# A change to a kernel

A Trainium2 kernel in raw Bass. Each change is traced through the code before it is run; then its result is given, and at the end why.

## The inputs

From the reference program:

~~~python
D_MODEL = 1024
BATCH = 1
SEQ = 512
DEPTH = 2
N_A_LAYERS = DEPTH // 2
N_B_LAYERS = DEPTH - N_A_LAYERS
SSM_GROUP = 16
SSM_GROUPS = D_MODEL // SSM_GROUP
SSM_STATE = 64
SSM_CHUNK = 128
DT_MIN = 1e-3
DT_MAX = 1e-1
HEAD_DIM = 64
N_HEADS = D_MODEL // HEAD_DIM
N_KV_HEADS = N_HEADS // 4
GQA_GROUP = N_HEADS // N_KV_HEADS
WINDOW = 128
ATTN_BLOCK = 128
ROPE_THETA = 500000.0
ROT_DIM = HEAD_DIM // 4
D_FF = 4 * D_MODEL
PLE_DIM = 256
RMS_EPS = 1e-6
NEG_INF = -1e30
RET_HEADS = 8
RET_DK = 64
RET_DV = 128
RET_CHUNK = 128
CONV_W = 1024
CONV_K = 3
MLA_HEADS = 8
MLA_NOPE = 128
MLA_ROPE = 64
MLA_DV = 128
Q_LORA = 384
KV_LORA = 256
ROPE_BASE = 10000.0
EPS = 1e-6
N_EVEN = (DEPTH + 1) // 2
N_ODD = DEPTH // 2
RET_QK = RET_HEADS * RET_DK
RET_V = RET_HEADS * RET_DV
EVEN_SPLITS = (RET_QK, RET_QK, RET_V, RET_V, CONV_W, CONV_W, CONV_W, CONV_W)
EVEN_IN = sum(EVEN_SPLITS)
EVEN_MIX = RET_V + CONV_W
MLA_QK = MLA_NOPE + MLA_ROPE
MLA_V = MLA_HEADS * MLA_DV
def setup_inputs(seed=0):
    out = dict(first_inputs(seed))
    for name, value in second_inputs(seed + 1).items():
        if name != "x":
            out[name + "_2"] = value
    return out
def setup_inputs(seed=0):
    import zlib
    import numpy as np
    out = dict(_drawn_inputs(seed))
    spreads = {}
    factors = {'norm_mix': 3.442,
     'ssm_lambda_re': 8.0,
     'kv_norm': 5.161,
     'attn_sinks': 3.323,
     'norm_ple': 8.0,
     'post_norm_2': 2.852,
     'even_conv_b_2': 8.0,
     'ret_gn_2': 5.016,
     'q_a_norm_2': 8.0,
     'kv_a_norm_2': 4.708}
    for name, (base, spread) in spreads.items():
        noise = np.random.default_rng([zlib.crc32(name.encode()), seed]).standard_normal(out[name].shape)
        drawn = base * np.exp(spread * noise) if base else spread * noise
        out[name] = __import__('jax').numpy.asarray(drawn.astype(out[name].dtype))
    for name, factor in factors.items():
        out[name] = (out[name] * factor).astype(out[name].dtype)
    return out
~~~

## The kernel

This version passes the check below. Parts that the changes do not touch are left out, as marked.

~~~python
from contextlib import ExitStack
import numpy as np
import concourse.bass as bass
from concourse import mybir
F32 = mybir.dt.float32
FR = mybir.dt.float32r
I32 = mybir.dt.int32
ALU = mybir.AluOpType
ACT = mybir.ActivationFunctionType
AX_X = mybir.AxisListType.X
P = 128
TOK = 512
D = 1024
KT = D // P
# ... lines 15 to 17 left out
EPS = 1e-6
NEG = -1e30
GR, GH, NST = 64, 16, 64
ST = P // GH
NC = TOK // ST
# ... lines 23 to 27 left out
HD, NKV, GQA, WIN = 64, 4, 4, 128
# ... lines 29 to 32 left out
RING = 4
# ... lines 34 to 45 left out
S0, SEG0, OUT0, NSTR, SEGS = {}, {}, {}, {}, {}
_s = _g = _o = 0
for _name, _n, _k in PHASES:
    S0[_name], SEG0[_name], OUT0[_name], NSTR[_name], SEGS[_name] = _s, _g, _o, _n, _k
# ... lines 50 to 52 left out
XT = {}
# ... lines 54 to 57 left out
    XT[_name] = _x
# ... lines 59 to 79 left out
class Chain:
# ... lines 81 to 84 left out
    def link(self, ins):
        ins.then_inc(self.sem, 1)
        self.n += 1
        self.eng.wait_ge(self.sem, self.now())
    def each(self, i, per):
        self.at, self.first = (i, per), self.n
# ... lines 91 to 93 left out
def program(nc, a):
    with ExitStack() as top:
# ... lines 96 to 99 left out
        ps = top.enter_context(nc.psum_tensor("ps", [P, 8, 512], F32))
        NRM, SX, SY, SZ = 4, 5, 6, 7
# ... lines 102 to 141 left out
        with ExitStack() as p0:
            X = {"P": tuple(area(p0, "P" + part, [P, 2, TOK], FR) for part in "hl")}
# ... lines 144 to 148 left out
        sq = area(main, "sq", [P, TOK])
        acc = area(main, "acc", [P, TOK])
        std = area(main, "std", [P, TOK])
        rstd = area(main, "rstd", [P, TOK])
        cols = area(main, "cols", [P, 64])
# ... lines 154 to 156 left out
        with ExitStack() as st:
# ... lines 158 to 170 left out
            with ExitStack() as st2:
# ... lines 172 to 174 left out
                sgr = area(st2, "sgr", [P, KT, TOK])
                cu = area(st2, "cu", [P, TOK + 2])
                cy = area(st2, "cy", [P, TOK])
# ... lines 178 to 201 left out
        lo_ready = sem("lo_ready")
        seg_done = sem("seg_done")
        evac = sem("evac")
        x_hi = sem("x_hi")
        x_lo = sem("x_lo")
        to_act = sem("to_act")
        to_dve = sem("to_dve")
        ssq_ready = sem("ssq_ready")
        sq_used = sem("sq_used")
        sq_made = sem("sq_made")
        nrm_ps = sem("nrm_ps")
        nrm_std = sem("nrm_std")
# ... lines 214 to 233 left out
        rk_ps, rs_ps, rk_sb, rs_sb, rkv_ps, rpv, r_ps, r_out = (
            sem(n) for n in ("rk_ps", "rs_ps", "rk_sb", "rs_sb", "rkv_ps", "rpv", "r_ps", "r_out"))
        def C(name):
            return cst[:, CC[name]]
        def gain(name, m):
            return gp[:, GC[name].start + m:GC[name].start + m + 1]
        eps = C("eps")
# ... lines 241 to 243 left out
        MSCALE = float(MN + MR) ** -0.5
        LAT_K = {"qb": 3, "kvb": 2}
        p_raw = tab[:, M8 - 16:M8, :].rearrange("p (k a) c -> p k (a c)", k=2)
        squares = (sq, cy)
# ... lines 248 to 267 left out
            for t in lags:
                eng.dma_start(T[GH * (ST - 1 - t):P, half, GH * t:GH * (t + 1), :], kst[0:GH * (t + 1), half, :, :]).then_inc(toep[half], 16)
        def out_place(sl):
            return (G if sl // 2 % 2 == 0 else E)[:, sl % 2, :, :]
        def output_matrices(eng, ch, sl, scratch):
            gs = slice(sl * SG, (sl + 1) * SG)
            return matrices(eng, ch, out_place(sl).rearrange("p g n -> p (g n)"), scratch, pwr, pwi, 1, by_group(bC[:, 0, :]), by_group(bC[:, 1, :]), gs, ALU.subtract)
# ... lines 275 to 281 stand in the diff
        def _(sp):
            sp.dma_start(lam[:, :, :], a["lam"]).then_inc(in_lam, 16)
            sp.dma_start(cst[:, :], a["cst"]).then_inc(in_cst, 16)
            sp.dma_start(gp[:, :], a["gp"]).then_inc(in_cst, 16)
            sp.dma_start(bB[:, :, :], a["bc"][:, 0:2, :]).then_inc(in_bc, 16)
            sp.dma_start(u[:, :, :], a["xch"]).then_inc(in_x, 16)
            sp.dma_start(gch[:, :], a["gch"]).then_inc(in_d, 16)
# ... lines 289 to 311 left out
            def next_strip(i, r):
                sp.wait_ge(lo_ready, RING * i + (r - RING + 1))
# ... lines 314 to 318 left out
            sp.wait_ge(seg_done, SEG0["glu"])
# ... lines 320 to 330 left out
        def _(pool):
            nc.gpsimd.memset(T[:, :, :, :], 0.0).then_inc(t_zero, 1)
            def low_strip(i, r):
                pool.wait_ge(hi_ready, RING * i + r + 1)
                for part in range(4):
                    cc = slice(part * D // 4, (part + 1) * D // 4)
                    last = nc.gpsimd.tensor_tensor(wlo[:, r, cc], raw[:, r, cc], whi[:, r, cc].bitcast(F32), ALU.subtract)
                last.then_inc(lo_ready, 1)
            low_strip(0, 0)
            for k in range(2):
                pool.wait_ge(x_hi, XT["p0"] + k + 1)
                nc.gpsimd.tensor_tensor(X["P"][1][:, k, :], p_raw[:, k, :], X["P"][0][:, k, :].bitcast(F32), ALU.subtract).then_inc(x_lo, 1)
# ... lines 343 to 348 left out
        def _(act):
            ch = Chain(act, act_ch)
            got = [0]
            nrm = [0]
            xs = [0]
            def split_strip(t, seg, slot=None, turn=None):
                if slot is None:
                    slot, turn = t % RING, t // RING + 1
                act.wait_ge(raw_in[slot], 16 * turn)
                if not isinstance(seg, int) or seg > 0:
                    act.wait_ge(seg_done, seg)
                nc.scalar.activation(whi[:, slot, :], raw[:, slot, :], ACT.Copy).then_inc(hi_ready, 1)
            def ahead(name, l):
                t = S0[name] + l + LEAD
                if t < NS:
                    split_strip(t, SEG0[name] + SEGS[name] * l)
            def ahead_loop(name, i, j):
                t = S0[name] + j + LEAD
                split_strip(None, SEG0[name] + SEGS[name] * j + SEGS[name] * RING * i, t % RING, t // RING + 1 + i)
            def answer(ins):
                ins.then_inc(to_dve, 1)
            def asked():
                got[0] += 1
                act.wait_ge(to_act, got[0])
            def high(dst, m, src, scale=None):
                if scale is None:
                    nc.scalar.activation(X[dst][0][:, m, :], src, ACT.Copy).then_inc(x_hi, 1)
# ... lines 376 to 385 stand in the diff
            act.wait_ge(in_cst, 32)
            nc.scalar.activation(tab[:, 5, :], tab[:, 1, :], ACT.Exp)
            nc.scalar.activation(tab[:, 6, :], tab[:, 4, :], ACT.Sin)
            ch.link(nc.scalar.activation(tab[:, 7, :], tab[:, 4, :], ACT.Abs))
            nc.scalar.activation(tab[:, 8, :], tab[:, 7, :], ACT.Sin, bias=C("halfpi"), scale=-1.0).then_inc(tabs, 1)
            act.wait_ge(in_x, 16)
            nc.scalar.activation(S[:, :, :], u[:, :, :], ACT.Square).then_inc(sq_x, 1)
            act.wait_ge(sq_x, 1)
            act.wait_ge(in_d, 48)
            for g in range(GR):
                last = nc.scalar.activation(u[:, g, :], u[:, g, :], ACT.Copy, scale=gch[:, g:g + 1])
            last.then_inc(u_gain, 1)
            def rotations(q):
                gs = slice(q * GQ, (q + 1) * GQ)
                act.wait_ge(turns, q + 1)
                nc.scalar.activation(Wsn[:, gs, :], Wc[:, gs, :], ACT.Sin, scale=C("turn"))
                ch.link(nc.scalar.activation(Wc[:, gs, :], Wc[:, gs, :], ACT.Abs))
                nc.scalar.activation(Wc[:, gs, :], Wc[:, gs, :], ACT.Sin, bias=C("halfpi"), scale=-2 * PI_IN).then_inc(w_ready, 1)
# ... lines 404 to 406 left out
            nc.scalar.activation(ssum[:, 1, :], ssum[:, 0, :], ACT.Sqrt, bias=eps, scale=1.0 / D).then_inc(std_x, 1)
            for sl in range(NSL):
# ... lines 409 to 420 left out
                nc.scalar.copy(vsb[:, :], ps[:, SX, :]).then_inc(v_sb, 1)
# ... lines 422 to 438 left out
            def feature_highs(pair):
                act.wait_ge(yt_ps, pair + 1)
                nc.scalar.activation(X["B"][0][:, 2 * pair:2 * pair + 2, :].rearrange("p m (c t) -> p m c t", t=ST), features, ACT.Copy).then_inc(x_hi, 2)
# ... lines 442 to 456 left out
            ahead("proj0", 0)
            ahead("proj0", 1)
            feature_highs(3)
            asked()
            ch.link(nc.scalar.activation(rcos[:, :], rsin[:, :], ACT.Abs))
            nc.scalar.activation(rsin[:, :], rsin[:, :], ACT.Sin)
            answer(nc.scalar.activation(rcos[:, :], rcos[:, :], ACT.Sin, bias=C("halfpi"), scale=-1.0))
            for m in range(KT):
                ahead("glu", 2 * m)
                ahead("glu", 2 * m + 1)
                o = OUT0["glu"] + 2 * m
                act.wait_ge(seg_done, SEG0["glu"] + 2 * m + 1)
                answer(nc.scalar.activation(sg[:, :], ps[:, o % RING, :], ACT.Sigmoid))
                asked()
                high("A", m, h[:, m, :], gain("mlp0", m))
                answer(nc.scalar.activation(sq[:, :], h[:, m, :], ACT.Square))
            def mlp(layer):
                root(D)
                for kind, c in (("up", 0), ("up", 1), ("down", 0), ("up", 2), ("down", 1), ("up", 3), ("down", 2), ("down", 3)):
                    name = f"{kind}{layer}_{c}"
                    if kind == "up":
                        dst = X[HIDDEN[layer][c % 2]][0]
                        with act.Fori(0, 8 // RING) as i:
                            for j in range(RING):
                                ahead_loop(name, i, j)
                                act.wait_ge(evac, OUT0[name] + RING * i + j + 1)
# ... lines 483 to 489 left out
                    else:
                        for m in range(KT):
                            ahead(name, m)
                            act.wait_ge(evac, OUT0[name] + m + 1)
                            high("B", m, h[:, m, :], gain(f"ple{layer}", m))
                            answer(nc.scalar.activation(sq[:, :], h[:, m, :], ACT.Square))
            def gate(layer):
                ahead(f"gate{layer}", 0)
                root(D)
                for m in range(KT):
                    act.wait_ge(evac, OUT0[f"gate{layer}"] + m + 1)
# ... lines 501 to 506 stand in the diff
                        high("C", m, h[:, m, :], gain("mix1", m))
                    else:
                        high("C", m, h[:, m, :], finpre[:, m:m + 1])
                        nc.scalar.activation(cy[:, :], h[:, m, :], ACT.Square, scale=gain("fin", m))
                    answer(nc.scalar.activation(sq[:, :], h[:, m, :], ACT.Square))
            mlp(0)
            gate(0)
            act.wait_ge(seg_done, SEG0["kv"])
            act.wait_ge(x_lo, XT["kvq"] + 16)
# ... lines 516 to 522 stand in the diff
            for j in range(2):
                act.wait_ge(vt_ps, j + 1)
                nc.scalar.copy(v1[:, :, j * P:(j + 1) * P], ps[:, NRM, :].rearrange("p (n d) -> p n d", n=NB)).then_inc(vt_done, 1)
            act.dma_start(sq[:, :], a["p"][1, :, 0, :]).then_inc(in_p, 16)
            act.dma_start(acc[:, :], a["p"][1, :, 1, :]).then_inc(in_p, 16)
            def exp1(un):
                b, q0 = un // 2 % 2, 16 * (un % SLOTS)
                sink = gain("sink", un // 4 * 2 + b)
                asked()
                for n in range(2):
                    nc.scalar.activation(sm1[:, un % SLOTS, n, :], sm1[:, un % SLOTS, n, :], ACT.Exp, bias=cols[:, q0 + 4 + n:q0 + 5 + n],
                                         scale=float(HD) ** -0.5, accum_out=cols[:, q0 + 6 + n:q0 + 7 + n])
                answer(nc.scalar.activation(cols[:, q0 + 8:q0 + 10], cols[:, q0 + 4:q0 + 6], ACT.Exp, bias=sink))
            exp1(0)
            exp1(1)
            for un in range(U1):
# ... lines 539 to 542 left out
                if un % 4 == 1 and un > 4:
                    m = un // 4 - 1
                    act.wait_ge(o_ps, m + 1)
                    high("A", m, ps[:, SX + m % 2, :])
                if un % 4 == 2 and un // 4 + 2 < NSTR["q"]:
                    ahead("q", un // 4 + 2)
            act.wait_ge(o_ps, KT)
            high("A", KT - 1, ps[:, SX + (KT - 1) % 2, :])
            act.wait_ge(in_p, 48)
            for k in range(2):
                high("C", k, (sq, acc)[k][:, :])
            for m in range(KT):
                ahead("wo", m)
                act.wait_ge(evac, OUT0["wo"] + m + 1)
                high("B", m, h[:, m, :], gain("mlp1", m))
                answer(nc.scalar.activation(sq[:, :], h[:, m, :], ACT.Square))
            for l in range(2):
                ahead("proj1", l)
# ... lines 561 to 572 stand in the diff
                act.wait_ge(vt_ps, n + 1)
                nc.scalar.copy(dst[:, :, m * P:(m + 1) * P], ps[:, bank, :].rearrange("p (n d) -> p n d", n=NB)).then_inc(vt_done, 1)
            for m in range(8):
                ahead("even", 8 + m)
                if m:
                    value(2 + m - 1, v2, m - 1)
            value(2 + 7, v2, 7)
            for m in range(8):
                ahead("even", 16 + m)
                act.wait_ge(evac, E0 + 16 + m + 1)
                nc.scalar.activation(sgr[:, m, :], ev[:, m % 2, :], ACT.Silu).then_inc(silu_done, 1)
            def head_squares(hh):
                act.wait_ge(r_ps, hh + 1)
                nc.scalar.activation(sq[:, :], ps[:, (SZ, SY)[hh % 2], :], ACT.Square).then_inc(ssq_ready, 1)
            for t in range(8):
                jp = t // 2
                ahead("even", 24 + 4 * t)
                if t % 2:
                    head_squares(2 * jp)
                ahead("even", 24 + 4 * t + 1)
                if t % 2:
                    root(P)
                    head_squares(2 * jp + 1)
                ahead("even", 24 + 4 * t + 2)
                asked()
                answer(nc.scalar.activation(cy[:, :], cu[:, 0:TOK], ACT.Identity, bias=gain("cb", t), scale=gain("cw", t)))
                if t % 2:
                    act.wait_ge(r_out, 2 * jp + 1)
                    root(P)
                ahead("even", 24 + 4 * t + 3)
                act.wait_ge(evac, E0 + 24 + 4 * t + 4)
                answer(nc.scalar.activation(sg[:, :], ev[:, 0, :], ACT.Silu))
                asked()
                high("A", t, cy[:, :])
            act.wait_ge(seg_done, SEG0["eout"])
            for hh in range(RH):
                act.wait_ge(r_out, hh + 1)
                high("C", hh, sgr[:, hh, :])
            def post(name):
                for m in range(KT):
                    for l in ((2 * m, 2 * m + 1) if name == "eout" else (m,)):
                        ahead(name, l)
                    act.wait_ge(evac, OUT0[name] + m + 1)
                    answer(nc.scalar.activation(sq[:, :], (ybuf if name == "eout" else ybuf3)[:, m, :], ACT.Square))
# ... lines 617 to 622 stand in the diff
                if m >= 2:
                    act.wait_ge(sq_used, m - 1)
# ... lines 625 to 631 stand in the diff
                high("L", m, kn[:, m, :], gain("qa", m) if m < 3 else gain("kva", m - 3))
                answer(nc.scalar.activation(sq[:, :], kn[:, m, :], ACT.Square))
                if m == 2:
                    root(QL)
            for l in range(NSTR["qb"]):
                ahead("qb", l)
            root(KL)
            for l in range(NSTR["kvb"]):
                ahead("kvb", l)
            for m in range(8):
                value(10 + m, v3, m, (SZ, NRM)[m % 2])
            def exp3(un):
                n, q0 = (un % NB + 1) * P, 8 * (un % SLOTS)
                asked()
                answer(nc.scalar.activation(sm3[:, un % SLOTS, 0:n], sm3[:, un % SLOTS, 0:n], ACT.Exp, bias=cols[:, q0 + 1:q0 + 2],
                                            scale=MSCALE, accum_out=cols[:, q0 + 2:q0 + 3]))
            def gates(m):
                act.wait_ge(evac, OUT0["mgate"] + m + 1)
# ... lines 650 to 652 left out
            for un in range(U3):
# ... lines 654 to 660 left out
                if un % NB == 1 and un > NB:
                    act.wait_ge(o_out, un // NB)
                    high("C", un // NB - 1, sg[:, :])
                if un % NB == 2:
                    ahead("mgate", un // NB)
            gates(MH - 1)
            act.wait_ge(o_out, MH)
            high("C", MH - 1, sg[:, :])
            post("oout")
            assert xs[0] == XT["oo"] + 8
        @block.tensor
        def _(pe):
            nrm = [0]
            def product(slot, k, bank, xh, xl, first, last):
                w = slice(k * P, (k + 1) * P)
                out = ps[:, bank, :]
                nc.tensor.matmul(out, whi[:, slot, w], xh, start=first, stop=False)
                nc.tensor.matmul(out, whi[:, slot, w], xl, start=False, stop=False)
                return nc.tensor.matmul(out, wlo[:, slot, w], xh, start=False, stop=last)
            def short_strip(name, l, per, k_tiles, x, xt, x0=0, banks=None):
                slot = (S0[name] + l) % RING
                pe.wait_ge(lo_ready, S0[name] + l + 1)
                for q in range(per):
                    o = OUT0[name] + per * l + q
                    bank = o % RING if banks is None else banks[q]
                    if o >= RING:
                        pe.wait_ge(evac, o - RING + 1)
                    for k in range(k_tiles):
                        pe.wait_ge(x_lo, xt + x0 + k + 1)
                        last = product(slot, q * k_tiles + k, bank, X[x][0][:, x0 + k, :], X[x][1][:, x0 + k, :], k == 0, k == k_tiles - 1)
                    last.then_inc(seg_done, 1)
# ... lines 692 to 707 left out
            for sl in range(NSL):
# ... lines 709 to 718 left out
                for g in range(SG):
                    last = nc.tensor.matmul(ps[:, SX, g * NC:(g + 1) * NC], ET[:, g, :], u[:, sl * SG + g, :], start=True, stop=True)
# ... lines 721 to 742 left out
            def features_of(pair):
                pe.wait_ge(yg_ready, 2 * pair + 2)
                if pair:
                    pe.wait_ge(x_lo, XT["y"] + 2 * pair)
                for t in range(ST):
                    last = nc.tensor.transpose(ps[:, SY + t // 4, t % 4 * P:(t % 4 + 1) * P], yt[:, pair % 2, t, :, :].rearrange("p g h -> p (g h)"), C("ident"))
# ... lines 749 to 757 left out
            short_strip("proj0", 0, 4, 2, "P", XT["p0"], banks=(0, 1, NRM, SX))
            features_of(3)
            def strip(name, l, j, x, xt, step=1, each=None):
                slot, bank = (S0[name] + j) % RING, (OUT0[name] + j) % RING
                pe.wait_ge(lo_ready, S0[name] + l + 1)
                pe.wait_ge(evac, OUT0[name] + l - RING + 1)
                for k in range(KT):
                    if j == 0:
                        pe.wait_ge(x_lo, xt + step * k + 1)
                    last = product(slot, k, bank, X[x][0][:, k, :], X[x][1][:, k, :], k == 0, k == KT - 1)
# ... lines 768 to 773 stand in the diff
                    pe.wait_ge(lo_ready, S0[name] + l + 1)
                    pe.wait_ge(evac, OUT0[name] + l)
                for k in (2 * part, 2 * part + 1):
                    last = product(slot, k, NRM, X[x][0][:, k, :], X[x][1][:, k, :], k == 0, k == KT - 1)
                if part == 3:
                    last.then_inc(seg_done, 1)
            def add_squares(k):
                pe.wait_ge(sq_made, k + 1)
                last = nc.tensor.matmul(ps[:, NRM, :], C("ones"), squares[k % 2][:, :], start=(k == 0), stop=(k == KT - 1))
                last.then_inc(sq_used if k < KT - 1 else nrm_ps, 1)
            def strips(name, x, xt, step=1, n=8, between=None):
                if between is None:
                    with pe.Fori(0, n // RING) as i:
                        for j in range(RING):
                            strip(name, RING * i + j, j, x, xt, step)
                else:
                    for l in range(n):
                        strip(name, l, l, x, xt, step)
                        if l == 0:
                            between()
            def norm(src=None, bank=NRM):
                nrm[0] += 1
                pe.wait_ge(ssq_ready, nrm[0])
                nc.tensor.matmul(ps[:, bank, :], C("ones"), acc[:, :] if src is None else src, start=True, stop=True).then_inc(nrm_ps, 1)
            def mlp(layer):
                for kind, c in (("up", 0), ("up", 1), ("down", 0), ("up", 2), ("down", 1), ("up", 3), ("down", 2), ("down", 3)):
                    if kind == "up":
                        strips(f"up{layer}_{c}", MLP_IN[layer], XT[f"mlp{layer}"], between=None if c else norm)
                    else:
                        strips(f"down{layer}_{c}", HIDDEN[layer][c % 2], XT[f"hid{layer}_{c}"])
                strips(f"gate{layer}", "B", XT[f"gate{layer}"], between=norm)
            def partners(n, perm, src, bank):
                nc.tensor.matmul(ps[:, bank, :], C(perm), src, start=True, stop=True).then_inc(rope_ps, 1)
            def transposes(src, bank, n=NB):
                for k in range(n):
                    last = nc.tensor.transpose(ps[:, bank, k * P:(k + 1) * P], src[:, k * P:(k + 1) * P], C("ident"))
                return last
# ... lines 811 to 817 stand in the diff
            partners(1, "perm1", kv1[:, 1, :], SY)
            for j in range(2):
                if j:
                    pe.wait_ge(vt_done, j)
                transposes(kv1[:, 2 + j, :], NRM).then_inc(vt_ps, 1)
            partners(2, "perm1", q1[:, 0, :], SZ)
            pe.wait_ge(vt_done, 2)
            for part in range(4):
                strip_part("q", 1, part, "C")
# ... lines 827 to 836 left out
            def values1(un):
# ... lines 838 to 842 left out
                if un % 4 == 0 and m >= 2:
                    pe.wait_ge(x_lo, XT["o"] + m - 1)
                for k in range(2):
                    n = un % 2 * 2 + k
                    for kb in range(2):
# ... lines 848 to 850 left out
                        last = nc.tensor.matmul(ps[r, SX + m % 2, n * P:(n + 1) * P], v, pt1[:, un % 2, (2 * k + kb) * P:(2 * k + kb + 1) * P],
# ... lines 852 to 856 left out
            for un in range(U1):
                m = un // 4
                if m + 2 < KT:
                    strip_part("q", m + 2, un % 4, "C")
                if un % 4 == 0 and m + 1 < KT:
                    pe.wait_ge(rope_done, 3 + m)
                    pe.wait_ge(evac, OUT0["q"] + m + 2)
# ... lines 864 to 869 left out
                for k in range(4):
                    last = nc.tensor.transpose(ps[:, 2 + un % 2, k * P:(k + 1) * P], sm1[:, un % SLOTS, k // 2, k % 2 * P:(k % 2 + 1) * P], C("ident"))
                last.then_inc(pt_ps, 1)
                if un:
                    values1(un - 1)
            values1(U1 - 1)
            strips("wo", "A", XT["o"])
            for l in range(2):
                short_strip("proj1", l, 4, 2, "C", XT["p1"])
# ... lines 879 to 889 stand in the diff
                    pe.wait_ge(rope_done, 10 + m - 1)
                partners(10 + m, "perm2", (q2 if m < 4 else k2)[:, m % 4, :], SX + m % 2)
                if m:
                    pe.wait_ge(evac, OUT0["even"] + 8 + m)
                    if m > 1:
                        pe.wait_ge(vt_done, 2 + m - 1)
                    transposes(ev[:, (m - 1) % 2, :], SZ).then_inc(vt_ps, 1)
            pe.wait_ge(evac, OUT0["even"] + 16)
            pe.wait_ge(vt_done, 2 + 7)
            transposes(ev[:, 1, :], SZ).then_inc(vt_ps, 1)
            with pe.Fori(0, 8 // RING) as i:
                for j in range(RING):
                    strip("even", 16 + RING * i + j, 16 + j, "C", XT["even"])
            pe.wait_ge(rope_done, 18)
            pe.wait_ge(vt_done, 10)
            def ret_scores(jp):
# ... lines 906 to 908 left out
                transposes(k2[:, jp, :], SX).then_inc(rk_ps, 1)
# ... lines 910 to 915 left out
            def ret_keys_values(jp):
                pe.wait_ge(rk_sb, jp + 1)
                for n in range(NB - 1):
                    for b in range(2):
                        hh = 2 * jp + b
                        last = nc.tensor.matmul(ps[64 * b:64 * b + 64, SX, n * P:(n + 1) * P], k2[:, jp, n * P + 64 * b:n * P + 64 * b + 64],
                                                v2[:, n, hh * P:(hh + 1) * P], start=True, stop=True)
                last.then_inc(rkv_ps, 1)
            def ret_out(jp, b):
# ... lines 925 to 927 left out
                for n in range(NB):
                    cc = slice(n * P, (n + 1) * P)
                    last = nc.tensor.matmul(ps[:, (SZ, SY)[b], cc], v2[:, n, hh * P:(hh + 1) * P], ev[:, 1, cc], start=True, stop=(n == 0))
                    if n:
                        last = nc.tensor.matmul(ps[:, (SZ, SY)[b], cc], acc[r, cc], q2[r, jp, cc], start=False, stop=True)
                last.then_inc(r_ps, 1)
            for l in range(32):
                even(24 + l)
# ... lines 936 to 942 left out
                elif l % 8 == 4:
                    norm(sq[:, :])
                    ret_out(jp, 1)
                elif l % 8 == 5:
                    norm(sq[:, :])
            with pe.Fori(0, 2) as i:
                for j in range(8):
                    slot, bank = (S0["eout"] + j) % RING, (OUT0["eout"] + j // 2) % RING
                    pe.wait_ge(lo_ready, S0["eout"] + j + 1 + 8 * i)
                    if j % 2 == 0:
                        pe.wait_ge(evac, OUT0["eout"] + j // 2 - RING + 1 + 4 * i)
                    x, xt = ("A", XT["conv"]) if j % 2 == 0 else ("C", XT["ret"])
                    for k in range(KT):
                        if j < 2:
                            pe.wait_ge(x_lo, xt + k + 1)
# ... lines 958 to 970 stand in the diff
            for l in range(NSTR["kvb"]):
                short_strip("kvb", l, 4, 2, "L", XT["lat"], 3)
                pe.wait_ge(evac, OUT0["kvb"])
                if l >= 2:
                    pe.wait_ge(rope_done, 18 + l)
                partners(19 + l, "perm2", qr[:, l, :], SX + l % 2)
            for m in range(8):
                pe.wait_ge(evac, OUT0["kvb"] + 8 + m + 1)
# ... lines 979 to 982 left out
                transposes(sm3[:, m % SLOTS, :], (SZ, NRM)[m % 2]).then_inc(vt_ps, 1)
            pe.wait_ge(evac, OUT0["mgate"])
# ... lines 985 to 992 left out
            def values3(un):
# ... lines 994 to 997 left out
                for kb in range(n + 1):
                    last = nc.tensor.matmul(ps[:, SX + hh % 2, n * P:(n + 1) * P], v3[:, kb, hh * P:(hh + 1) * P], ev[:, un % 2, kb * P:(kb + 1) * P],
# ... lines 1000 to 1005 left out
            for un in range(U3):
                strip_part("mgate", un // 4, un % 4, "A")
# ... lines 1008 to 1016 left out
            strips("oout", "C", XT["oo"])
            norm()
        @block.vector
        def _(dve):
            ch = Chain(dve, dve_ch)
            V = nc.vector
            asks, given, nrm = [0], [0], [0]
            xs = [XT["y"]]
# ... lines 1025 to 1093 left out
            V.tensor_scalar(bC[:, 0, :], bC[:, 0, :], C("sgn"), None, ALU.mult).then_inc(c_ready, 1)
            def gc(x):
                return x.rearrange("p (g c) -> p g c", g=SG)
            def scan(sl):
# ... lines 1098 to 1105 left out
                V.tensor_tensor_scan(z2[:, :], dec[:, :, :].rearrange("p g c -> p (g c)"), z1[:, :], 0.0, ALU.mult, ALU.add).then_inc(z_ready, 1)
# ... lines 1107 to 1114 left out
            def inputs(sl):
# ... lines 1116 to 1121 left out
                matrices(V, ch, E[:, sl % 2, :, :].rearrange("p g n -> p (g n)"), bt[:, :], pEr, sEi, 0, b1, b2, gs, ALU.add).then_inc(e_ready, 1)
# ... lines 1123 to 1132 left out
            V.tensor_reduce(ssum[:, 0, :], ps[:, NRM, :].rearrange("p (g c) -> p c g", c=NC), AX_X, ALU.add).then_inc(ss_x, 1)
# ... lines 1134 to 1142 left out
            for sl in range(NSL):
                if sl in (NSL // 2, NSL - 1):
                    b = int(sl == NSL - 1)
                    dve.wait_ge(k_out, b + 1)
                    V.tensor_tensor(kst[0:GH, b, :, :], kst[0:GH, b, :, :], skip[:, b, :, :], ALU.add).then_inc(kst_ready, 1)
# ... lines 1148 to 1153 left out
            def ask(ins):
                ins.then_inc(to_act, 1)
                asks[0] += 1
# ... lines 1157 to 1159 left out
            def out_ready(name, o, ends=1):
                dve.wait_ge(seg_done, SEG0[name] + ends * (o + 1))
            def bank(name, o):
                return ps[:, (OUT0[name] + o) % RING, :]
            def low(dst, m, src, g=None):
# ... lines 1165 to 1167 left out
                if g is None:
                    V.tensor_tensor(lo, src, hi, ALU.subtract).then_inc(x_lo, 1)
                else:
                    V.scalar_tensor_tensor(lo, src, g, hi, ALU.mult, ALU.subtract).then_inc(x_lo, 1)
            adds = [0]
            def start_sum():
                V.memset(acc[:, :], 0.0).then_inc(acc_add, 1)
                adds[0] += 1
            def add_square(last):
                dve.wait_ge(acc_add, adds[0])
                V.tensor_tensor(acc[:, :], acc[:, :], sq[:, :], ALU.add).then_inc(ssq_ready if last else acc_add, 1)
                adds[0] += not last
            def root(dst=rstd):
                nrm[0] += 1
                dve.wait_ge(nrm_std, nrm[0])
                ch.link(V.reciprocal(dst[:, :], std[:, :]))
            def scaled(name, o, dst, ends=1, at=None, by=None):
                out_ready(name, o, ends)
                V.tensor_tensor(dst, bank(name, o) if at is None else ps[:, at, :], (rstd if by is None else by)[:, :], ALU.mult).then_inc(evac, 1)
            def rotate(n, src, dst, part_bank, cos, sin, s1, s2):
# ... lines 1188 to 1190 left out
                V.tensor_tensor(dst, s1, s2, ALU.add).then_inc(rope_done, 1)
            def feature_lows(pair):
                xs[0] += 2
                dve.wait_ge(x_hi, xs[0])
                for m in (2 * pair, 2 * pair + 1):
                    V.tensor_tensor(by_token(X["B"][1][:, m, :]), features[:, m % 2, :, :], by_token(X["B"][0][:, m, :].bitcast(F32)), ALU.subtract).then_inc(x_lo, 1)
            for sl in range(2, 6):
                outputs(sl)
            dve.wait_ge(x_lo, XT["p0"] + 2)
# ... lines 1200 to 1205 left out
            for m in range(4):
                out_ready("proj0", m)
                V.tensor_copy(ple[:, m, :], ps[:, (0, 1, NRM, SX)[m], :]).then_inc(evac, 1)
            feature_lows(3)
            for m in range(4, KT):
                out_ready("proj0", m)
                V.tensor_copy(ple[:, m, :], bank("proj0", m)).then_inc(evac, 1)
            dve.wait_ge(in_pos, 16)
            ch.link(V.tensor_copy(rsin[:, :], rcos[:, :].bitcast(I32)))
            ch.link(V.tensor_scalar(rsin[:, :], rsin[:, :], C("inv"), None, ALU.mult))
            reduce_angle(rsin[:, :], rcos[:, :])
            ask(V.tensor_scalar(rsin[:, :], rsin[:, :], -PI_IN, PI_IN, ALU.max, ALU.min))
            answered()
            start_sum()
            for m in range(KT + 1):
                if m == 0:
                    dve.wait_ge(in_h, 32)
                if m:
                    low("A", m - 1, h[:, m - 1, :], gain("mlp0", m - 1))
                    answered()
                    add_square(m == KT)
                if m < KT:
                    answered()
                    out_ready("glu", 2 * m + 1)
                    V.tensor_tensor(ev[:, 0, :], bank("glu", 2 * m + 1), sg[:, :], ALU.mult).then_inc(evac, 2)
                if m < KT:
                    dve.wait_ge(evac, OUT0["glu"] + 2 * m + 2)
                    ask(V.tensor_tensor(h[:, m, :], h[:, m, :], ev[:, 0, :], ALU.add))
                    dve.wait_ge(to_act, asks[0])
            def mlp(layer):
                root()
                for kind, c in (("up", 0), ("up", 1), ("down", 0), ("up", 2), ("down", 1), ("up", 3), ("down", 2), ("down", 3)):
                    name = f"{kind}{layer}_{c}"
                    if kind == "up":
                        x = X[HIDDEN[layer][c % 2]]
                        with dve.Fori(0, 8 // RING) as i:
                            for j in range(RING):
                                o = RING * i + j
                                dve.wait_ge(seg_done, SEG0[name] + o + 1)
                                V.scalar_tensor_tensor(ev[:, 0, :], bank(name, j), 0.0, rstd[:, :], ALU.max, ALU.mult).then_inc(evac, 1)
                                dve.wait_ge(x_hi, xs[0] + o + 1)
                                V.tensor_tensor(x[1][:, o, :], sg[:, :], x[0][:, o, :].bitcast(F32), ALU.subtract).then_inc(x_lo, 1)
                        xs[0] += 8
                    elif c < CHUNKS - 1:
                        with dve.Fori(0, 8 // RING) as i:
                            for j in range(RING):
                                o = RING * i + j
                                dve.wait_ge(seg_done, SEG0[name] + o + 1)
                                V.tensor_tensor(h[:, o, :], bank(name, j), h[:, o, :], ALU.add).then_inc(evac, 1)
                    else:
                        dve.wait_ge(evac, OUT0[name])
                        start_sum()
                        for m in range(KT):
                            out_ready(name, m)
                            V.tensor_tensor(h[:, m, :], bank(name, m), h[:, m, :], ALU.add).then_inc(evac, 1)
                            dve.wait_ge(evac, OUT0[name] + m + 1)
                            low("B", m, h[:, m, :], gain(f"ple{layer}", m))
                            answered()
                            add_square(m == KT - 1)
# ... lines 1265 to 1270 stand in the diff
                if layer == 1:
                    ch.link(V.memset(acc2, 0.0))
                def finish(m):
                    if layer == 0:
                        low("A", m, h[:, m, :], gain("kvn", m))
                        low("C", m, h[:, m, :], gain("mix1", m))
                        answered()
                        add_square(m == KT - 1)
                    else:
# ... lines 1280 to 1290 stand in the diff
                    if m:
                        finish(m - 1)
                    if m < KT:
                        answered()
                        ch.link(V.tensor_tensor(ev[:, 1, :], sg[:, :], ple[:, m, :], ALU.mult))
                        ask(V.tensor_tensor(h[:, m, :], h[:, m, :], ev[:, 1, :], ALU.add))
                        dve.wait_ge(to_act, asks[0])
            mlp(0)
            gate(0)
            root()
            dve.wait_ge(seg_done, SEG0["kv"])
            V.memset(k1[:, :, 0:P], 0.0)
            for o in range(4):
                scaled("kv", o, kv1[:, o, :])
            scaled("q", 0, q1[:, 0, :])
            dve.wait_ge(evac, OUT0["q"] + 1)
            dve.wait_ge(in_a1, 32)
            rc, rs = rope1[:, 0, :], rope1[:, 1, :]
            for j in range(2):
                rotate(j, kv1[:, j, :], k1[:, j, P:], ps[:, SX + j, :], rc, rs, ev[:, 0, :], ev[:, 1, :])
# ... lines 1311 to 1313 left out
            def masked_max(un):
                q0 = 16 * (un % SLOTS)
                mx, mm, ng = cols[:, q0:q0 + 2], cols[:, q0 + 2:q0 + 4], cols[:, q0 + 4:q0 + 6]
                msk = msk1[:, 0:2, :] if un % 2 == 0 else msk1[:, 1:3, :]
                dve.wait_ge(sc_ps, un + 1)
                V.tensor_tensor(sm1[:, un % SLOTS, :, :], ps[:, un % 2, :].rearrange("p (n k) -> p n k", n=2), msk, ALU.add).then_inc(sc_out, 1)
# ... lines 1320 to 1322 left out
                ask(V.tensor_scalar(ng, mm, -1.0, None, ALU.mult))
            def normed(un):
                q0 = 16 * (un % SLOTS)
                rsum, es, dn, rc_ = (cols[:, q0 + k:q0 + k + 2] for k in (6, 8, 10, 12))
                answered()
                ch.link(V.tensor_tensor(dn, rsum, es, ALU.add))
                ch.link(V.reciprocal(rc_, dn))
# ... lines 1330 to 1332 left out
            scaled("q", 1, q1[:, 1, :], at=NRM)
            masked_max(0)
            masked_max(1)
            for un in range(U1):
# ... lines 1337 to 1344 left out
                if un % 4 == 2 and un > 4:
                    low("A", un // 4 - 1, ps[:, SX + (un // 4 - 1) % 2, :])
                if un % 4 == 3 and un // 4 + 2 < KT:
                    scaled("q", un // 4 + 2, q1[:, un // 4 + 2, :], at=NRM)
            low("A", KT - 1, ps[:, SX + (KT - 1) % 2, :])
            dve.wait_ge(in_p, 48)
            for k in range(2):
                low("C", k, (sq, acc)[k][:, :])
            dve.wait_ge(x_lo, xs[0])
            start_sum()
            for m in range(KT):
                out_ready("wo", m)
                V.tensor_tensor(h[:, m, :], bank("wo", m), h[:, m, :], ALU.add).then_inc(evac, 1)
                dve.wait_ge(evac, OUT0["wo"] + m + 1)
                low("B", m, h[:, m, :], gain("mlp1", m))
                answered()
                add_square(m == KT - 1)
            for o in range(8):
                out_ready("proj1", o)
                V.tensor_copy(ple[:, o, :], bank("proj1", o)).then_inc(evac, 1)
            mlp(1)
# ... lines 1366 to 1380 stand in the diff
            V.memset(cu[:, 0:2], 0.0)
            for m in range(8):
                if m >= 2:
                    dve.wait_ge(vt_ps, 2 + m - 1)
                scaled("even", 8 + m, ev[:, m % 2, :])
                qk = (q2 if m < 4 else k2)[:, m % 4, :]
                if m == 0:
                    dve.wait_ge(evac, OUT0["even"] + 8)
                rotate(10 + m, qk, qk, ps[:, SX + m % 2, :], rcos[:, :], rsin[:, :], acc[:, :], cy[:, :])
                dve.wait_ge(rope_done, 10 + m + 1)
            for m in range(8):
# ... lines 1392 to 1395 left out
                scaled("even", 16 + m, ev[:, m % 2, :])
            dve.wait_ge(silu_done, 8)
            E0 = OUT0["even"]
# ... lines 1399 to 1406 left out
            def decayed(jp):
                dve.wait_ge(rk_ps, jp + 1)
                dve.wait_ge(rs_ps, 2 * jp + 2)
                for b in range(2):
                    cc = slice(64 * b, 64 * b + 64)
                    last = V.tensor_scalar(by_chunk(k2[:, jp, :])[:, :, cc], by_chunk(ps[:, SX, :])[:, :, cc],
# ... lines 1413 to 1416 left out
            def states(jp):
                dve.wait_ge(rkv_ps, jp + 1)
                ch.link(V.tensor_copy(acc[:, P:2 * P], ps[:, SX, 0:P]))
                gam = cst[:, CC["gam"].start + jp:CC["gam"].start + jp + 1]
                for n in range(2, NB):
                    last = V.scalar_tensor_tensor(acc[:, n * P:(n + 1) * P], acc[:, (n - 1) * P:n * P], gam,
                                                  ps[:, SX, (n - 1) * P:n * P], ALU.mult, ALU.add)
# ... lines 1424 to 1426 left out
            def head_out(jp, b):
                hh = 2 * jp + b
                nrm[0] += 1
                dve.wait_ge(nrm_std, nrm[0])
                ch.link(V.reciprocal(std[:, :], std[:, :]))
                ch.link(V.tensor_tensor(std[:, :], ps[:, (SZ, SY)[b], :], std[:, :], ALU.mult))
                V.scalar_tensor_tensor(sgr[:, hh, :], std[:, :], gain("gn", hh), sgr[:, hh, :], ALU.mult, ALU.mult).then_inc(r_out, 1)
            for k in range(8):
                o, jp = 24 + 4 * k, k // 2
                scaled("even", o, cu[:, 2:])
                scaled("even", o + 1, ev[:, 0, :])
                dve.wait_ge(evac, E0 + o + 2)
# ... lines 1439 to 1463 left out
            def post(name, buf, g, ends):
                start_sum()
                for m in range(KT):
                    out_ready(name, m, ends)
                    V.tensor_copy(buf[:, m, :], bank(name, m)).then_inc(evac, 1)
# ... lines 1469 to 1490 left out
            for m in range(5):
# ... lines 1492 to 1504 left out
                if m == 2:
                    dve.wait_ge(nrm_ps, nrm[0] + 1)
# ... lines 1507 to 1512 left out
            dve.wait_ge(x_lo, xs[0])
# ... lines 1514 to 1524 left out
            dve.wait_ge(evac, OUT0["mgate"])
            dve.wait_ge(vt_ps, 18)
            dve.wait_ge(in_cm, 16)
            def masked_max3(un):
                n, q0 = (un % NB + 1) * P, 8 * (un % SLOTS)
                dve.wait_ge(sc_ps, U1 + un + 1)
                V.tensor_tensor(sm3[:, un % SLOTS, 0:n], ps[:, un % 2, 0:n], cm[:, TOK - n:TOK], ALU.add).then_inc(sc_out, 1)
# ... lines 1532 to 1534 left out
            def normed3(un):
# ... lines 1536 to 1538 left out
                V.tensor_scalar(sm3[:, un % SLOTS, 0:n], sm3[:, un % SLOTS, 0:n], cols[:, q0 + 3:q0 + 4], None, ALU.mult).then_inc(p_ready, 1)
            def gated(hh):
                dve.wait_ge(o_ps, KT + hh + 1)
                dve.wait_ge(silu_done, 8 + hh + 1)
                V.tensor_tensor(sg[:, :], ps[:, SX + hh % 2, :], sg3[:, hh, :], ALU.mult).then_inc(o_out, 1)
# ... lines 1544 to 1612 left out
def layouts(v):
# ... lines 1614 to 1641 left out
    def cols(x):
# ... lines 1643 to 1649 left out
    xt = x.reshape(NC, ST, GR, GH)[:, ::-1]
# ... lines 1651 to 1676 left out
~~~

## The check

Each version is built for the chip and then run in the instruction-level simulator with its race detector on. The run must end, and the outputs must be finite and agree with the reference within bounds. A version can fail by a data race, a semaphore race, a deadlock, NaN or inf, wrong values, a read of memory that it has not written, or a refusal by the build. The simulator fills memory that was never written with NaN and refuses most reads of bytes that still belong to an earlier tile.

## Change 1, to the kernel above

~~~diff
--- before.py
+++ after.py
@@ -275,7 +275,7 @@
         features = ps[:, SY:SZ + 1, :].rearrange("p b (t s c) -> p s c (b t)", t=ST // 2, s=2)
         def by_token(x):
             return x.rearrange("p (c t) -> p c t", t=ST)
-        finpre = cols[:, 0:KT]
+        finpre, eps2 = cols[:, 0:KT], cols[:, KT:KT + 1]
         acc2 = cu[:, 2:]
         block = top.enter_context(nc.Block())
         @block.sync
@@ -376,10 +376,10 @@
                 else:
                     nc.scalar.activation(X[dst][0][:, m, :], src, ACT.Copy, scale=scale).then_inc(x_hi, 1)
                 xs[0] += 1
-            def root(n):
+            def root(n, bias=eps):
                 nrm[0] += 1
                 act.wait_ge(nrm_ps, nrm[0])
-                nc.scalar.activation(std[:, :], ps[:, NRM, :], ACT.Sqrt, bias=eps, scale=1.0 / n).then_inc(nrm_std, 1)
+                nc.scalar.activation(std[:, :], ps[:, NRM, :], ACT.Sqrt, bias=bias, scale=1.0 / n).then_inc(nrm_std, 1)
             act.wait_ge(in_lam, 16)
             nc.scalar.activation(tab[:, 0, :], lam[:, 2, :], ACT.Exp).then_inc(tabs, 1)
             act.wait_ge(ang, 1)
@@ -501,6 +501,8 @@
                     answer(nc.scalar.activation(sg[:, :], ev[:, 0, :], ACT.Sigmoid))
                     if m + 1 < KT:
                         ahead(f"gate{layer}", m + 1)
+                    else:
+                        ahead(("kv", "even")[layer], 0)
                     asked()
                     if layer == 0:
                         high("A", m, h[:, m, :], gain("kvn", m))
@@ -516,7 +518,7 @@
             act.dma_start(rope1[:, :, :], a["rope1"]).then_inc(in_a1, 16)
             act.dma_start(msk1[:, :, :], a["msk1"]).then_inc(in_a1, 16)
             root(D)
-            for l in range(NSTR["kv"]):
+            for l in range(1, NSTR["kv"]):
                 ahead("kv", l)
             for l in range(2):
                 ahead("q", l)
@@ -561,12 +563,11 @@
             mlp(1)
             gate(1)
             E0 = OUT0["even"]
-            for l in range(2):
-                ahead("even", l)
-            root(D)
+            ahead("even", 1)
+            root(D, eps2)
             nrm[0] += 1
-            asked()
-            nc.scalar.activation(std[:, :], sq[:, :], ACT.Sqrt, bias=eps, scale=1.0 / D).then_inc(nrm_std, 1)
+            act.wait_ge(nrm_ps, nrm[0])
+            nc.scalar.activation(sq[:, :], ps[:, SX, :], ACT.Sqrt, bias=eps, scale=1.0 / D).then_inc(nrm_std, 1)
             for l in range(2, 8):
                 ahead("even", l)
             def value(n, dst, m, bank=SZ):
@@ -617,6 +618,7 @@
                 root(D)
             post("eout")
             act.dma_start(cm[:, :], a["cm"]).then_inc(in_cm, 16)
+            ahead("odd", 0)
             for m in range(KT):
                 asked()
                 high("A", m, h[:, m, :], gain("pre1", m))
@@ -625,7 +627,6 @@
                 nc.scalar.activation(squares[m % 2][:, :], h[:, m, :], ACT.Square).then_inc(sq_made, 1)
             root(D)
             O0 = OUT0["odd"]
-            ahead("odd", 0)
             for m in range(5):
                 ahead("odd", 1 + m)
                 act.wait_ge(evac, O0 + 1 + m + 1)
@@ -768,6 +769,17 @@
                     if each is not None:
                         each(k)
                 last.then_inc(seg_done, 1)
+            def first_strips(name, n, x, xt, step=1, each=None):
+                pe.wait_ge(lo_ready, S0[name] + n)
+                pe.wait_ge(evac, OUT0[name] + n - RING)
+                for k in range(KT):
+                    pe.wait_ge(x_lo, xt + step * k + 1)
+                    for l in range(n):
+                        last = product((S0[name] + l) % RING, k, (OUT0[name] + l) % RING, X[x][0][:, k, :], X[x][1][:, k, :], k == 0, k == KT - 1)
+                        if k == KT - 1:
+                            last.then_inc(seg_done, 1)
+                    if each is not None:
+                        each(k)
             def strip_part(name, l, part, x):
                 slot = (S0[name] + l) % RING
                 if part == 0:
@@ -811,7 +823,9 @@
             short_strip("proj0", 1, 4, 2, "P", XT["p0"])
             strips("glu", "B", XT["y"], n=16)
             mlp(0)
-            strips("kv", "A", XT["kvq"], 2, n=NSTR["kv"], between=norm)
+            first_strips("kv", 3, "A", XT["kvq"], 2)
+            norm()
+            strip("kv", 3, 3, "A", XT["kvq"], 2)
             strip("q", 0, 0, "C", XT["kvq"] + 1, 2)
             pe.wait_ge(evac, OUT0["q"] + 1)
             partners(0, "perm1", kv1[:, 0, :], SX)
@@ -879,11 +893,13 @@
             mlp(1)
             def even(l):
                 strip("even", l, l, "C", XT["even"])
-            for l in range(8):
+            first_strips("even", 3, "C", XT["even"])
+            nrm[0] += 1
+            norm(acc2)
+            nrm[0] -= 1
+            nc.tensor.matmul(ps[:, SX, :], C("ones"), acc[:, :], start=True, stop=True).then_inc(nrm_ps, 1)
+            for l in range(3, 8):
                 even(l)
-                if l == 1:
-                    norm()
-                    norm(acc2, SX)
             for m in range(8):
                 even(8 + m)
                 if m >= 2:
@@ -958,13 +974,13 @@
                         last = product(slot, k, bank, X[x][0][:, k, :], X[x][1][:, k, :], j % 2 == 0 and k == 0, j % 2 == 1 and k == KT - 1)
                     last.then_inc(seg_done, 1)
             norm()
-            for l in range(NSTR["odd"]):
-                strip("odd", l, l, "A", XT["odd"], each=None if l else add_squares)
-                if l == 1:
+            first_strips("odd", 2, "A", XT["odd"], each=add_squares)
+            for l in range(2, NSTR["odd"]):
+                strip("odd", l, l, "A", XT["odd"])
+                if l == 2:
                     pe.wait_ge(evac, OUT0["odd"] + 1)
                     partners(18, "perm2", kr, SX)
-                if l == 4:
-                    norm()
+            norm()
             for l in range(NSTR["qb"]):
                 short_strip("qb", l, 2, 3, "L", XT["lat"])
             norm()
@@ -1265,6 +1281,7 @@
             def gate(layer):
                 name = f"gate{layer}"
                 if layer == 1:
+                    V.memset(eps2, EPS * EPS)
                     ch.link(V.tensor_tensor(finpre, gp[:, GC["fin"]], gp[:, GC["pre0"]], ALU.mult))
                 root()
                 start_sum()
@@ -1280,11 +1297,9 @@
                         low("C", m, h[:, m, :], finpre[:, m:m + 1])
                         answered()
                         add_square(m == KT - 1)
-                        last = V.tensor_tensor(acc2, acc2, cy[:, :], ALU.add)
-                        if m < KT - 1:
-                            ch.link(last)
-                        else:
-                            last.then_inc(ssq_ready, 1)
+                        ch.link(V.tensor_tensor(acc2, acc2, cy[:, :], ALU.add))
+                        if m == KT - 1:
+                            V.scalar_tensor_tensor(acc2, acc[:, :], EPS, acc2, ALU.mult, ALU.add).then_inc(ssq_ready, 1)
                 for m in range(KT + 1):
                     if m < KT:
                         scaled(name, m, ev[:, 0, :])
@@ -1366,15 +1381,11 @@
             gate(1)
             root()
             nrm[0] += 1
-            dve.wait_ge(nrm_ps, nrm[0])
-            ch.link(V.tensor_tensor(sq[:, :], ps[:, SX, :], rstd[:, :], ALU.mult))
-            V.tensor_copy(sgr[:, KT - 1, :], rstd[:, :])
-            ask(V.tensor_tensor(sq[:, :], sq[:, :], rstd[:, :], ALU.mult))
-            dve.wait_ge(nrm_std, nrm[0])
-            ch.link(V.reciprocal(sq[:, :], std[:, :]))
-            ch.link(V.tensor_tensor(rstd[:, :], rstd[:, :], sq[:, :], ALU.mult))
             for o in range(8):
                 scaled("even", o, (q2 if o < 4 else k2)[:, o % 4, :])
+                if o == 3:
+                    dve.wait_ge(nrm_std, nrm[0])
+                    ch.link(V.reciprocal(sgr[:, KT - 1, :], sq[:, :]))
             for m in range(KT):
                 last = V.scalar_tensor_tensor(h[:, m, :], h[:, m, :], gain("fin", m), sgr[:, KT - 1, :], ALU.mult, ALU.mult)
             ch.link(last)
~~~

### Trace

1. The diff, in order.
- `eps2 = cols[:, KT:KT + 1]` is a new name inside `cols`.
- ACT `root(n, bias=eps)` gains a bias argument.
- ACT `gate` issues strip 0 of the next phase's `ahead` at m=7. The `kv` and `even` loops start at 1.
- ACT after `gate(1)`: `root(D, eps2)`, then a Sqrt from bank SX into `sq`, gated by `nrm_ps`.
- ACT `ahead("odd", 0)` moves earlier.
- PE gains `first_strips`, used for `kv` (3), `even` (3) and `odd` (2).
- PE after `gate(1)`: `norm(acc2)` into NRM with the counter raised and then lowered, and a matmul of `acc` into SX.
- PE moves `partners(18)` to l==2 and the later `norm()` after the last odd strip.
- DVE memsets `eps2` and forms `acc2` with EPS times `acc`.
- DVE drops the old two-step norm and takes a reciprocal of `sq` into `sgr[:, KT-1, :]` at o==3.

2. Are the new numbers right? With S1 the sum of squares of h and S2 that of the gained h, the old code gave r1 = 1/sqrt(S1/D + e) and r1/sqrt(S2·r1²/D + e). That equals 1/sqrt(S2/D + e·S1/D + e²). The new `acc2` is EPS·acc + S2's partials, the matmul sums partitions, and `root(D, eps2)` adds EPS². They agree. `sgr[:, KT-1, :]` is r1, from SX with `eps`, as before.

3. Who writes `eps2` before ACT reads it? `V.memset(eps2, EPS * EPS)` runs in `gate(1)` on DVE. DVE's later `ssq_ready` increments reach PE, then `nrm_ps`, then ACT. Column 8 lies beside `finpre` 0..7, without overlap. Closed.

4. Does the final `scalar_tensor_tensor` read finished operands? It reads `acc` (from `add_square(True)`) and `acc2`. The `ch.link` before it waits for the acc2 add, which was issued after the acc add on DVE, a queue the Trainium skill (PSUM page) calls strict FIFO, with a pipe drained between ops. The semaphore wait stands between. Closed.

5. Does `first_strips` deadlock? `split_strip` waits `seg_done >= SEG0 + l` for strip l+LEAD. That leaves a strip's slot free when LEAD is 3, though LEAD's line is left out. Then gate's m+1 calls through l=7 split up to strip 10, which is `kv` strip 2, so strips 0 to 2 need nothing from `kv`. The m=7 call needs only that all gate strips are finished, and ACT has already passed `evac` for gate output 8. For banks, n=3 waits `evac >= OUT0 - 1`. Strip 2's bank was last used by output OUT0-2, whose evacuation makes the count OUT0-1. With n=2, `OUT0 - 2` covers output OUT0-3. Closed.

6. Is `sq` free when ACT writes it, and SX when it is reused? ACT waits `nrm_ps` for the second matmul. That matmul follows PE's waits on `ssq_ready`, which follow DVE's last read of `sq`. DVE waits `nrm_std` before o=4, so evacuations past 4 come after ACT has read SX; `partners(10)` comes after strip 8 and its evacuation wait. `acc` is rewritten by `rotate` later on DVE, also after that wait. Closed.

7. Does the odd phase order hold? `add_squares` runs once per k inside `first_strips`, eight times, with `nrm_ps` at k=7. Strip 5 needs `evac` to reach OUT0+2 and its split from ACT's `ahead("odd", 2)` at m=1, both before ACT's `root(QL)` at m=2. The final `norm()` can then be issued. No cycle shows.

8. What does the PE counter hold? `norm` does `nrm[0] += 1` and `pe.wait_ge(ssq_ready, nrm[0])`. Increments of `ssq_ready`:
- glu sum: 1
- down0_3: 2
- gate0: 3
- wo: 4
- down1_3: 5
- gate1 `add_square(True)`: 6
- gate1 acc2: 7

PE norms: up0_0 waits 1, gate0 2, kv 3, up1_0 4, gate1 5. The old pair waited 6 and 7 and left nrm at 7. The new lines read `nrm[0] += 1` (6), `norm(acc2)` (7, waits 7, correct for both), then `nrm[0] -= 1` (6).

9. Is the decrement balanced? The explicit matmul of `acc` does not touch nrm, and both DVE increments still occur. The counter therefore ends at 6 while the semaphore is at 7. The next PE `norm` is the retention one, `norm(sq[:, :])` at l%8==4 for jp=0. It sets nrm to 7 and waits `ssq_ready >= 7`, already true. The intended partner is ACT's `head_squares(0)`, which writes `sq` and makes the count 8.

10. Does any other wait order that read? Before it, PE runs `even(28)`, whose `strip` waits `lo_ready` for strip 28 and `evac >= OUT0 + 25`. Strip 28 was split by an earlier `ahead`, LEAD strips back, before `head_squares(0)`, and output 24's evacuation is DVE's `scaled("even", o, cu[:, 2:])`, which does not depend on it. The `x_lo` wait applies only to j==0. `head_squares(0)` itself waits `r_ps >= 1`, from `ret_out(0, 0)` on PE, which must precede it, so ACT's Square is free to run while PE goes on through strip 28 and the norm matmul. Lines 936 to 942 are left out, but they are other branches of the same `if` and the printed branch opens with the norm.

11. What follows? The matmul reads `sq` with nothing ordering ACT's `Square` into it, and `nrm_ps` then rises early, so `root(P)` may use a wrong sum. Every later norm (jp up to 3, eout, odd, qb, oout) is also one short.

12. Forecast. The off-by-one on `ssq_ready` is certain on every schedule: the first retention `norm(sq[:, :])` is unordered with ACT's write of `sq`. It is met before any output is compared, so the race detector should report a data race on `sq`, with wrong values only behind it. The other changes closed.

Verdict before the run: it fails with a data race (chance of passing: 4 in 100).

### Result

The version failed with a data race.

~~~text
RaceCondition: Single-core race (core 0)
READ(sq) without proper synchronization with prior op WRITE(sq) which is Activation instruction #793, but this READ is only synchronized with Activation instructions through #788.
Prior Instruction I-2166 : ACT Activation wait:S[r_ps]>=1 out=[dt.float32@sq_set:[[512, 128], [1, 512]]] in=[dt.float32@ps_set+3584:[[4096, 128], [1, 512]], 0, 1, 0] func=ActivationFunctionType.Square  update:S[ssq_ready]++1
Current Instruction I-7957 :  PE Matmult wait:S[ssq_ready]>=7 out=[dt.float32@ps_set+2048:[[4096, 128], [1, 512]]] in=[dt.float32@sq_set:[[512, 128], [1, 512]], dt.float32@cst_set+384:[[594, 128], [1, 128]]] start_tensor_calc=True stop_tensor_calc=True tile_size=(128, 128) tile_position=(0, 0)  update:S[nrm_ps]++1
~~~

## Trying a fix

Step 9 found this fault. `nrm[0] -= 1` makes the first retention `norm(sq[:, :])` (I-7957) wait `ssq_ready` for 7, a count reached before `head_squares(0)` (I-2166, Activation #793) writes `sq`. Removing the decrement makes that wait 8 and restores every later PE norm.

~~~diff
--- before.py
+++ after.py
@@ -897,5 +897,4 @@
             nrm[0] += 1
             norm(acc2)
-            nrm[0] -= 1
             nc.tensor.matmul(ps[:, SX, :], C("ones"), acc[:, :], start=True, stop=True).then_inc(nrm_ps, 1)
             for l in range(3, 8):
~~~

PE leaves the paired norm at 7, matching the seven increments of `ssq_ready`, so the retention norm waits for 8, which only `head_squares(0)` supplies, and later norms align as before the change. The producers are unchanged, so no surplus wait arises. What remains is a hidden fault in the moved odd strips, the earlier `ahead` calls or the folded epsilon; the printed waits for these close, which leaves a modest risk. Chance of passing: 90 in 100.

The patched version passed the check.

The run confirms that dropping `nrm[0] -= 1` clears the race and that no hidden fault shows in the simulator; the patched version was not run on a chip. The patch cures the fault: the wait on 8 is the one that the unchanged kernel had. It gives up no part of the change, since `eps2`, `first_strips`, the early `ahead` calls and the moved odd norm all stay. The printed lines show no other place to mend.

## Why change 1 failed

The rule, from the code, is that PE's `norm` raises a Python counter and then waits `ssq_ready` at that number, so the counter must rise once per `ssq_ready` increment. Before the change, two `norm` calls after `gate(1)` matched its two increments, and that kept every later wait in step.

A chip is exposed too. The Trainium skill's architecture overview says that the engines run in parallel and that unsynchronised access to the same memory is a real hazard. PE runs strip 28 before the read, which may often hide the fault; how often a wrong sum would appear is not run.

The trace in hindsight. Steps 8 to 10 decided the case, and they hold: the count of seven increments, the unbalanced decrement, and the strip and `evac` waits that do not order the read. Step 5 rested on an assumed LEAD of 3, and step 10 on the guess that the left-out PE lines are "other branches of the same `if`". The message bears step 10 out as to the order: the read is synchronised with Activation only through #788, and the write is #793. Since the patched version keeps `eps2`, `first_strips`, the early `ahead` calls and the moved odd norm, the doubts closed in steps 2 to 7 are settled for the simulator.

To carry over. When a change adjusts by hand a build-time counter that feeds semaphore waits, count every increment of that semaphore up to the point and check that the next wait asks for the count that its own producer's increment makes.
